# A change to a kernel

A Trainium2 kernel in Tile. Each change is traced through the code before it is run; then its result is given, and at the end why.

## The inputs

From the reference program:

~~~python
D_MODEL = 1024
BATCH = 1
SEQ = 1024
DEPTH = 1
MIX_WIDTH = D_MODEL
ATT_WIDTH = MIX_WIDTH // 2
GMLP_WIDTH = MIX_WIDTH - ATT_WIDTH
ATT_HEAD_DIM = 64
N_ATT_HEADS = ATT_WIDTH // ATT_HEAD_DIM
N_GMLP_GROUPS = 8
GMLP_GROUP_DIM = GMLP_WIDTH // N_GMLP_GROUPS
CHUNK = 128
Q_BLOCK = 128
D_FF = 2816
CONV_WIDTH = 3
EPS = 1e-6
Q_END = ATT_WIDTH
K_END = 2 * ATT_WIDTH
V_END = 3 * ATT_WIDTH
U_END = V_END + GMLP_WIDTH
G_END = U_END + GMLP_WIDTH
IN_COLS = G_END + N_ATT_HEADS
kernel_name = "fox_gmlp_convffn_hybrid"
_drawn_inputs = setup_inputs
def setup_inputs(seed: int = 0) -> dict:
    key = jax.random.key(seed)
    ks = jax.random.split(key, 16)
    f32 = jnp.float32
    x = jax.random.normal(ks[0], (BATCH, SEQ, D_MODEL), f32)
    norm_mix_g = 1.0 + 0.02 * jax.random.normal(ks[1], (DEPTH, D_MODEL), f32)
    w_in = jax.random.normal(ks[2], (DEPTH, D_MODEL, IN_COLS), f32) * D_MODEL ** -0.5
    b_forget = 2.0 + 0.5 * jax.random.normal(ks[3], (DEPTH, N_ATT_HEADS), f32)
    gmlp_norm_g = 1.0 + 0.02 * jax.random.normal(ks[4], (DEPTH, GMLP_WIDTH), f32)
    w_spatial = jax.random.normal(ks[5], (DEPTH, N_GMLP_GROUPS, CHUNK, CHUNK), f32) * CHUNK ** -0.5
    b_spatial = 1.0 + 0.1 * jax.random.normal(ks[6], (DEPTH, N_GMLP_GROUPS, CHUNK), f32)
    w_out = jax.random.normal(ks[7], (DEPTH, MIX_WIDTH, D_MODEL), f32) * MIX_WIDTH ** -0.5
    norm_ffn_g = 1.0 + 0.02 * jax.random.normal(ks[8], (DEPTH, D_MODEL), f32)
    w_up = jax.random.normal(ks[9], (DEPTH, D_MODEL, 2 * D_FF), f32) * D_MODEL ** -0.5
    conv_w = jax.random.normal(ks[10], (DEPTH, CONV_WIDTH, 2 * D_FF), f32) * CONV_WIDTH ** -0.5
    conv_b = 0.01 * jax.random.normal(ks[11], (DEPTH, 2 * D_FF), f32)
    w_down = jax.random.normal(ks[12], (DEPTH, D_FF, D_MODEL), f32) * D_FF ** -0.5
    norm_final_g = 1.0 + 0.02 * jax.random.normal(ks[13], (D_MODEL,), f32)
    return {"x": x, "norm_mix_g": norm_mix_g, "w_in": w_in, "b_forget": b_forget,
            "gmlp_norm_g": gmlp_norm_g, "w_spatial": w_spatial, "b_spatial": b_spatial,
            "w_out": w_out, "norm_ffn_g": norm_ffn_g, "w_up": w_up, "conv_w": conv_w,
            "conv_b": conv_b, "w_down": w_down, "norm_final_g": norm_final_g}
def setup_inputs(seed=0):
    import zlib
    import numpy as np
    out = dict(_drawn_inputs(seed))
    spreads = {}
    factors = {'norm_mix_g': 3.543,
     'gmlp_norm_g': 8.0,
     'norm_ffn_g': 4.552,
     'conv_b': 22.153,
     'norm_final_g': 7.537}
    for name, (base, spread) in spreads.items():
        noise = np.random.default_rng([zlib.crc32(name.encode()), seed]).standard_normal(out[name].shape)
        drawn = base * np.exp(spread * noise) if base else spread * noise
        out[name] = __import__('jax').numpy.asarray(drawn.astype(out[name].dtype))
    for name, factor in factors.items():
        out[name] = (out[name] * factor).astype(out[name].dtype)
    return out
~~~

## The kernel

This version passes the check below.

~~~python
from contextlib import ExitStack
import concourse.bass as bass
import concourse.tile as tile
from concourse import mybir
from concourse.masks import make_identity
from concourse._compat import with_exitstack
F32 = mybir.dt.float32
F32R = mybir.dt.float32r
BF16 = mybir.dt.bfloat16
AF = mybir.ActivationFunctionType
ALU = mybir.AluOpType
AX = mybir.AxisListType
P = 128
EPS = 1e-6
BIG = 3.0e38
NFF = 22
C_G1, C_G2, C_GF, C_BS, C_CW = 0, 8, 16, 24, 32
C_CB = C_CW + 44 * 3
C_N = C_CB + 44
@with_exitstack
def block_kernel(ctx: ExitStack, tc: tile.TileContext, xT, xtok, wtm, wqk, wf, cpk, bfv,
                 ggain, wsp, wout, wup, wdn, outT):
    nc = tc.nc
    act, dve, pool, pe, sp = nc.scalar, nc.vector, nc.gpsimd, nc.tensor, nc.sync
    cst = ctx.enter_context(tc.tile_pool(name="cst", bufs=1))
    sml = ctx.enter_context(tc.tile_pool(name="sml", bufs=8))
    big = ctx.enter_context(tc.tile_pool(name="big", bufs=1))
    drm = ctx.enter_context(tc.tile_pool(name="drm", bufs=1, space=bass.MemoryType.DRAM))
    psd = ctx.enter_context(tc.tile_pool(name="psd", bufs=2, space=bass.MemoryType.PSUM))
    psb = ctx.enter_context(tc.tile_pool(name="psb", bufs=4, space=bass.MemoryType.PSUM))
    uid = [0]
    def nm(s):
        uid[0] += 1
        return f"{s}_{uid[0]}"
    BUFS = {"x1": 4, "x2": 4, "t3": 1, "t2": 1, "t01": 1, "pt": 3, "V": 4, "H": 4, "G": 4, "A": 2,
            "whl": 2, "raw": 3}
    def sb(tag, shape, dt=F32):
        return big.tile(shape, dt, tag=tag, bufs=BUFS[tag], name=nm(tag))
    def bank():
        return psb.tile([P, 512], F32, tag="b", name=nm("pb"))
    def dbl():
        return psd.tile([P, 1024], F32, tag="d", name=nm("pd"))
    def f32(ap):
        return ap.bitcast(F32)
    cp = cst.tile([P, C_N], F32, name="cp")
    sp.dma_start(out=cp, in_=cpk)
    g1 = cp[:, C_G1:C_G1 + 8]
    g2 = cp[:, C_G2:C_G2 + 8]
    gf = cp[:, C_GF:C_GF + 8]
    bs = cp[:, C_BS:C_BS + 8]
    eps = cst.tile([P, 1], F32, name="eps")
    one = cst.tile([P, 1], F32, name="one")
    lim = cst.tile([P, 1], F32, name="lim")
    dve.memset(eps, EPS)
    dve.memset(one, 1.0)
    dve.memset(lim, BIG)
    ident = cst.tile([P, P], F32, name="ident")
    make_identity(nc, ident)
    identb = cst.tile([P, P], BF16, name="identb")
    dve.tensor_copy(identb, ident)
    maskb = cst.tile([P, P], BF16, name="maskb")
    pool.memset(maskb, 0.0)
    pool.affine_select(out=maskb, in_=maskb, pattern=[[-1, P]], compare_op=ALU.is_ge,
                       fill=BIG, base=0, channel_multiplier=1)
    ones = cst.tile([P, P], F32R, name="ones")
    pool.memset(f32(ones), 1.0)
    bf_sb = cst.tile([8, 1], F32, name="bf_sb")
    rstd1 = cst.tile([P, 8], F32, name="rstd1")
    ss1 = cst.tile([P, 8], F32, name="ss1")
    ncq = cst.tile([P, 8, 8], F32, name="ncq")
    qd = drm.tile([8, 2, 64, 1024], F32, name="qd")
    kd = drm.tile([8, 2, 64, 1024], F32, name="kd")
    rbd = drm.tile([8, P], F32, name="rbd")
    ncd = drm.tile([8, 1024], F32, name="ncd")
    XTAG = [("x1", "x1"), ("x1", "x1"), ("x2", "x2"), ("x2", "x2"), ("t3",), ("t2",), ("t01", "pt"), ("pt", "pt")]
    def xtile(k):
        if len(XTAG[k]) == 1:
            t = sb(XTAG[k][0], [P, 2, 1024], F32R)
            return t[:, 0, :], t[:, 1, :]
        return tuple(sb(g, [P, 1024], F32R) for g in XTAG[k])
    X = [None] * 8
    def load_x(k):
        xr = sb("raw", [P, 1024])
        X[k] = xtile(k)
        parts = [(0, 512), (512, 1024)] if k == 0 else [(0, 1024)]
        for a, b in parts:
            sp.dma_start(out=xr[:, a:b], in_=xT[k * P:(k + 1) * P, a:b])
        for a, b in parts:
            act.activation(X[k][0][:, a:b], xr[:, a:b], AF.Copy, scale=g1[:, k:k + 1])
            dve.scalar_tensor_tensor(out=X[k][1][:, a:b], in0=xr[:, a:b], scalar=g1[:, k:k + 1],
                                     in1=f32(X[k][0][:, a:b]), op0=ALU.mult, op1=ALU.subtract)
    def split_w(src, hl, hi_eng="act", lo_eng="dve"):
        h, l = hl
        if hi_eng == "act":
            act.copy(h, src)
        elif hi_eng == "pool":
            pool.tensor_copy(h, src)
        else:
            dve.tensor_copy(h, src)
        eng = dve if lo_eng == "dve" else pool
        eng.tensor_tensor(out=l, in0=src, in1=f32(h), op=ALU.subtract)
    def tm_block(bi, first, evac):
        d0, d1 = dbl(), dbl()
        banks = [bank() for _ in range(4)] + [d0[:, 0:512], d0[:, 512:1024],
                                              d1[:, 0:512], d1[:, 512:1024]]
        for kk in range(4):
            if first:
                load_x(2 * kk)
            wr = sb("raw", [P, 2, 512])
            whl = sb("whl", [P, 2, 2, 512], F32R)
            if first and kk == 0:
                for j in range(2):
                    sp.dma_start(out=wr[:, j, :], in_=wtm[bi, kk, :, j, :])
                    split_w(wr[:, j, :], (whl[:, 0, j, :], whl[:, 1, j, :]))
            else:
                sp.dma_start(out=wr, in_=wtm[bi, kk])
                split_w(wr, (whl[:, 0], whl[:, 1]))
            if first:
                load_x(2 * kk + 1)
            for j in range(2):
                k = 2 * kk + j
                for tt in range(8):
                    xs = slice(tt * P, (tt + 1) * P)
                    pe.matmul(banks[tt], X[k][0][:, xs], whl[:, 0, j, :], start=(k == 0), stop=False)
                    pe.matmul(banks[tt], X[k][0][:, xs], whl[:, 1, j, :], start=False, stop=False)
                    pe.matmul(banks[tt], X[k][1][:, xs], whl[:, 0, j, :], start=False, stop=(k == 7))
        for tt in range(8):
            evac(tt, banks[tt])
    def rstd_pass():
        for c in range(4):
            xa = sb("A", [P, 2, 1024])
            sp.dma_start(out=xa, in_=xtok[2 * c * P:(2 * c + 2) * P, :].rearrange("(j p) d -> p j d", p=P))
            for j in range(2):
                tt = 2 * c + j
                act.activation(xa[:, j, :], xa[:, j, :], AF.Square, accum_out=ss1[:, tt:tt + 1])
        act.activation(rstd1, ss1, AF.Sqrt, bias=eps[:, 0:1], scale=1.0 / 1024)
        dve.reciprocal(rstd1, rstd1)
    vgt = []
    def evac_vg(tt, ps):
        if tt % 4 == 0:
            vgt.append(sb("G", [P, 4, 512]))
        act.activation(vgt[tt // 4][:, tt % 4, :], ps, AF.Gelu_apprx_tanh, scale=rstd1[:, tt:tt + 1])
    ut = []
    def evac_u(tt, ps):
        if tt % 4 == 0:
            ut.append(sb("A", [P, 4, 512]))
        act.activation(ut[tt // 4][:, tt % 4, :], ps, AF.Gelu_apprx_tanh, scale=rstd1[:, tt:tt + 1])
    V = []
    def evac_v(tt, ps):
        if tt % 2 == 0:
            V.append(sb("V", [P, 2, 8, 2, 64], F32R))
        v = V[tt // 2]
        p3 = ps.rearrange("p (h d) -> p h d", h=8)
        act.activation(v[:, tt % 2, :, 0, :], p3, AF.Copy, scale=rstd1[:, tt:tt + 1])
        dve.scalar_tensor_tensor(out=v[:, tt % 2, :, 1, :], in0=p3, scalar=rstd1[:, tt:tt + 1],
                                 in1=f32(v[:, tt % 2, :, 0, :]), op0=ALU.mult, op1=ALU.subtract)
    pend = []
    tm_block(0, True, lambda tt, ps: pend.append((tt, ps)))
    rstd_pass()
    for tt, ps in pend:
        evac_vg(tt, ps)
    vgs = [None] * 4
    def gate_norm():
        gms = cst.tile([P, 64], F32, name="gms")
        gg = sb("raw", [P, 512])
        sp.dma_start(out=gg, in_=ggain.to_broadcast((P, 512)))
        for hf in range(2):
            sq = sb("G", [P, 4, 512])
            pool.tensor_tensor(out=sq, in0=vgt[hf], in1=vgt[hf], op=ALU.mult)
            dve.tensor_reduce(out=gms[:, hf * 32:(hf + 1) * 32],
                              in_=sq.rearrange("p t (g d) -> p (t g) d", d=64), axis=AX.X, op=ALU.add)
        act.activation(gms, gms, AF.Sqrt, bias=eps[:, 0:1], scale=1.0 / 64)
        dve.reciprocal(gms, gms)
        for c in range(4):
            vgs[c] = sb("H", [P, 2, 2, 8, 64], F32R)
        for hf in range(2):
            v3 = vgt[hf].rearrange("p t (g d) -> p (t g) d", d=64)
            dve.tensor_tensor(out=v3, in0=v3,
                              in1=gms[:, hf * 32:(hf + 1) * 32].unsqueeze(2).to_broadcast((P, 32, 64)),
                              op=ALU.mult)
            pool.tensor_tensor(out=vgt[hf], in0=vgt[hf], in1=gg.unsqueeze(1).to_broadcast((P, 4, 512)),
                               op=ALU.mult)
            for c in range(4):
                src = vgt[hf][:, :, c * P:(c + 1) * P].rearrange("p t (g d) -> p g t d", g=2)
                h = vgs[c][:, 0, :, hf * 4:hf * 4 + 4, :]
                l = vgs[c][:, 1, :, hf * 4:hf * 4 + 4, :]
                act.copy(h, src)
                dve.tensor_tensor(out=l, in0=src, in1=f32(h), op=ALU.subtract)
    gate_norm()
    tm_block(1, False, evac_u)
    rb = sb("G", [P, 1024])
    pst = bank()
    pe.transpose(pst[0:8, 0:P], rstd1, ident)
    rbt = sb("raw", [8, P])
    dve.tensor_copy(rbt, pst[0:8, 0:P])
    sp.dma_start(out=rbd, in_=rbt)
    sp.dma_start(out=rb, in_=rbd.rearrange("a b -> (a b)").unsqueeze(0).to_broadcast((P, 1024)))
    tm_block(2, False, evac_v)
    def forget():
        wf_sb = sb("raw", [P, 8, 8])
        sp.dma_start(out=wf_sb, in_=wf)
        sp.dma_start(out=bf_sb, in_=bfv)
        wf_hl = sb("raw", [P, 8, 64], F32R)
        pool.memset(f32(wf_hl), 0.0)
        dve.tensor_copy(wf_hl[:, :, 0:8], wf_sb)
        dve.tensor_tensor(out=wf_hl[:, :, 32:40], in0=wf_sb, in1=f32(wf_hl[:, :, 0:8]), op=ALU.subtract)
        z = sb("raw", [8, 1024])
        e = sb("raw", [8, 1024])
        for hf in range(2):
            ts_ = slice(hf * 512, hf * 512 + 512)
            ps = bank()
            for k in range(8):
                for s in range(2):
                    pe.matmul(ps[0:64, :], wf_hl[:, k, :], X[k][s][:, ts_], start=(k == 0 and s == 0),
                              stop=(k == 7 and s == 1))
            act.copy(z[:, ts_], ps[32:40, :])
            dve.tensor_tensor(out=z[:, ts_], in0=ps[0:8, :], in1=z[:, ts_], op=ALU.add)
        dve.tensor_tensor(out=z, in0=z, in1=rb[0:8, :], op=ALU.mult)
        dve.tensor_scalar(out=z, in0=z, scalar1=bf_sb[:, 0:1], scalar2=None, op0=ALU.add)
        dve.scalar_tensor_tensor(out=e, in0=z, scalar=-1.0, in1=z, op0=ALU.mult, op1=ALU.max)
        act.activation(e, e, AF.Exp, scale=-1.0)
        act.activation(e, e, AF.Ln, bias=one[0:8, 0:1])
        dve.tensor_scalar(out=z, in0=z, scalar1=-1.0, scalar2=0.0, op0=ALU.mult, op1=ALU.max)
        dve.tensor_tensor(out=z, in0=z, in1=e, op=ALU.add)
        dve.tensor_tensor_scan(out=e, data0=z, data1=z, initial=0.0, op0=ALU.add, op1=ALU.bypass)
        sp.dma_start(out=ncd, in_=e)
        ps = bank()
        for tt in range(8):
            pe.transpose(ps[:, tt * 8:(tt + 1) * 8], e[:, tt * P:(tt + 1) * P], ident[0:8, 0:8])
        dve.tensor_copy(ncq, ps[:, 0:64])
    forget()
    sgT = [None] * 4
    def spatial():
        wr = sb("raw", [P, 8, P])
        sp.dma_start(out=wr, in_=wsp)
        pool.affine_select(out=wr, in_=wr, pattern=[[0, 8], [1, P]], compare_op=ALU.is_ge,
                           fill=0.0, base=0, channel_multiplier=-1)
        ws = sb("whl", [P, 2, 8, P], F32R)
        split_w(wr, (ws[:, 0], ws[:, 1]))
        for g in range(8):
            c, j = g // 2, g % 2
            ps = bank()
            pe.matmul(ps, ws[:, 0, g, :], vgs[c][:, 0, j], start=True, stop=False)
            pe.matmul(ps, ws[:, 0, g, :], vgs[c][:, 1, j], start=False, stop=False)
            pe.matmul(ps, ws[:, 1, g, :], vgs[c][:, 0, j], start=False, stop=True)
            for hf in range(2):
                u3 = ut[hf][:, :, g * 64:(g + 1) * 64]
                dve.scalar_tensor_tensor(out=u3, in0=ps[:, hf * 256:(hf + 1) * 256].rearrange("p (t d) -> p t d", d=64),
                                         scalar=bs[:, g:g + 1], in1=u3, op0=ALU.add, op1=ALU.mult)
        for c in range(4):
            sgT[c] = sb("G", [P, 2, 1024], F32R)
            for hf in range(2):
                ps = bank()
                for t in range(4):
                    pe.transpose(ps[:, t * P:(t + 1) * P], ut[hf][:, t, c * P:(c + 1) * P], ident)
                o = slice(hf * 512, hf * 512 + 512)
                act.copy(sgT[c][:, 0, o], ps)
                dve.tensor_tensor(out=sgT[c][:, 1, o], in0=ps, in1=f32(sgT[c][:, 0, o]), op=ALU.subtract)
    def qk_proj(p):
        for w in range(2):
            wr = sb("raw", [P, 1024])
            sp.dma_start(out=wr, in_=wqk[2 * p + w])
            whl = sb("whl", [P, 2, 1024], F32R)
            split_w(wr, (whl[:, 0], whl[:, 1]))
            ps = dbl()
            for k in range(8):
                ks = slice(k * P, (k + 1) * P)
                for wi, xi in ((0, 0), (0, 1), (1, 0)):
                    for hf in range(2):
                        o = slice(hf * 512, hf * 512 + 512)
                        pe.matmul(ps[:, o], whl[:, wi, ks], X[k][xi][:, o], start=(k == 0 and wi == 0 and xi == 0),
                                  stop=(k == 7 and wi == 1))
            st = sb("H", [P, 2, 1024])
            dve.scalar_tensor_tensor(out=st[:, 1, :], in0=ps, scalar=(-0.125 if w == 0 else 1.0), in1=rb,
                                     op0=ALU.mult, op1=ALU.mult)
            act.copy(st[:, 0, :].bitcast(F32R), st[:, 1, :])
            pool.tensor_tensor(out=st[:, 1, :], in0=st[:, 1, :], in1=st[:, 0, :], op=ALU.subtract)
            dst = qd if w == 0 else kd
            for j in range(2):
                sp.dma_start(out=dst[2 * p + j].rearrange("s d t -> d s t"), in_=st[j * 64:(j + 1) * 64])
    qk_proj(0)
    spatial()
    for p in range(1, 4):
        qk_proj(p)
    attT = [None] * 4
    hT = [None] * 4
    TTAG = ["t01", "t01", "t2", "t3"]
    def att_head(h, order=(0, 1, 2, 3)):
        p, hh = h // 2, h % 2
        A, B = sb("x1", [P, 1024], F32R), sb("x1", [P, 1024], F32R)
        nck, B2 = sb("x2", [P, 1024]), sb("x2", [P, 1024], F32R)
        sp.dma_start(out=f32(A), in_=qd[h].rearrange("s d t -> (s d) t"))
        sp.dma_start(out=f32(B), in_=kd[h].rearrange("s d t -> (s d) t"))
        sp.dma_start(out=nck, in_=ncd[h:h + 1, :].to_broadcast((P, 1024)))
        sp.dma_start(out=f32(B2[0:64, :]), in_=kd[h, 1])
        sp.dma_start(out=f32(B2[64:128, :]), in_=kd[h, 0])
        if hh == 0:
            attT[p] = sb("A" if p < 2 else "G", [P, 2, 1024], F32R)
        po = None
        for i in order:
            w1, w2 = (2 * i + 1) * P, (2 * i + 2) * P
            tp = sb(TTAG[i], [P, w1 + w2])
            tj = (tp[:, 0:w1], tp[:, w1:w1 + w2])
            if i < 2:
                pd = dbl()
                pss = (pd[:, 0:512], pd[:, 512:1024])
            for jj in range(2):
                j = 2 * i + jj
                n = (j + 1) * P
                ps = pss[jj] if i < 2 else dbl()
                qs = slice(j * P, (j + 1) * P)
                t = tj[jj]
                pool.tensor_scalar(out=t, in0=nck[:, 0:n], scalar1=-1.0, scalar2=ncq[:, j, h:h + 1],
                                   op0=ALU.mult, op1=ALU.add)
                for c in range(0, n, 512):
                    e = min(n, c + 512)
                    last = e == n
                    pe.matmul(ps[:, c:e], A[:, qs], B[:, c:e], start=True, stop=False)
                    pe.matmul(ps[:, c:e], A[:, qs], B2[:, c:e], start=False, stop=not last)
                    if last:
                        pe.matmul(ps[:, n - P:n], identb, maskb, start=False, stop=True)
                mn = sml.tile([P, 1], F32, tag="mn", name=nm("mn"))
                rs = sml.tile([P, 1], F32, tag="rs", name=nm("rs"))
                dve.tensor_tensor_reduce(out=t, in0=ps[:, 0:n], in1=t, scale=1.0, scalar=lim[:, 0:1],
                                         op0=ALU.add, op1=ALU.min, accum_out=mn)
                act.activation(t, t, AF.Exp, bias=mn[:, 0:1], scale=-1.0, accum_out=rs)
                dve.reciprocal(rs, rs)
                pool.tensor_scalar(out=t, in0=t, scalar1=rs[:, 0:1], scalar2=1.0, op0=ALU.mult, op1=ALU.mult)
            if i % 2 == 0:
                po = bank()
            oc = (i % 2) * 256
            for k0 in range(0, 2 * i + 2, 2):
                pt = sb("pt", [P, 2, 512], F32R)
                ptr = bank()
                diag = k0 == 2 * i
                blocks = [(k0, 0, 0), (k0, 1, 128)] + ([(k0 + 1, 1, 256)] if diag else
                                                      [(k0 + 1, 0, 256), (k0 + 1, 1, 384)])
                w = 384 if diag else 512
                for k, jj, c in blocks:
                    pe.transpose(ptr[:, c:c + P], tj[jj][:, k * P:(k + 1) * P], ident)
                act.copy(pt[:, 0, 0:w], ptr[:, 0:w])
                dve.tensor_tensor(out=pt[:, 1, 0:w], in0=ptr[:, 0:w], in1=f32(pt[:, 0, 0:w]), op=ALU.subtract)
                for k in (k0, k0 + 1):
                    lhs = V[k // 2][:, k % 2, h, :, :].rearrange("p s d -> p (s d)")
                    half = k == 2 * i + 1
                    o = (k - k0) * 256
                    n = 128 if half else 256
                    oo = oc + (128 if half else 0)
                    for s in range(2):
                        pe.matmul(po[:, oo:oo + n], lhs, pt[:, s, o:o + n], start=(k == 0 and s == 0),
                                  stop=(s == 1 and half))
            if i % 2 == 1:
                hf = i // 2
                o = slice(hf * 512, hf * 512 + 512)
                r = slice(hh * 64, hh * 64 + 64)
                tm = sb("raw", [P, 512])
                act.copy(tm[r], po[64:128, :])
                dve.tensor_tensor(out=tm[r], in0=po[0:64, :], in1=tm[r], op=ALU.add)
                act.copy(attT[p][r, 0, o], tm[r])
                pool.tensor_tensor(out=attT[p][r, 1, o], in0=tm[r], in1=f32(attT[p][r, 0, o]), op=ALU.subtract)
    def sg_out(dp):
        wr = sb("raw", [P, 2, 512])
        sp.dma_start(out=wr, in_=wout[1, dp])
        whl = sb("whl", [P, 2, 2, 512], F32R)
        split_w(wr, (whl[:, 0], whl[:, 1]), "act", "pool")
        hT[dp] = sb("H", [P, 2, 1024])
        sp.dma_start(out=hT[dp], in_=xT[2 * dp * P:(2 * dp + 2) * P, :].rearrange("(j p) t -> p j t", p=P))
        for j in range(2):
            for hf in range(2):
                o = slice(hf * 512, hf * 512 + 512)
                ps = bank()
                for k in range(4):
                    ks = slice(k * P, (k + 1) * P)
                    pe.matmul(ps, whl[:, 0, j, ks], sgT[k][:, 0, o], start=(k == 0), stop=False)
                    pe.matmul(ps, whl[:, 0, j, ks], sgT[k][:, 1, o], start=False, stop=False)
                    pe.matmul(ps, whl[:, 1, j, ks], sgT[k][:, 0, o], start=False, stop=(k == 3))
                dve.tensor_tensor(out=hT[dp][:, j, o], in0=ps, in1=hT[dp][:, j, o], op=ALU.add)
    FILL = {}
    for h in range(8):
        att_head(h)
        if h == 3:
            for c in range(4):
                sg_out(c)
    xn = [None] * 8
    wo = []
    for dp in range(4):
        wr = sb("raw", [P, 2, 512])
        sp.dma_start(out=wr, in_=wout[0, dp])
        whl = sb("whl" if dp < 2 else "V", [P, 2, 2, 512], F32R)
        split_w(wr, (whl[:, 0], whl[:, 1]), "act", "pool")
        wo.append(whl)
    def row_rstd(acc, hl, rrow, n):
        act.copy(hl[0], acc)
        dve.tensor_tensor(out=hl[1], in0=acc, in1=f32(hl[0]), op=ALU.subtract)
        ps = bank()
        pe.matmul(ps[:, 0:n], ones, hl[0], start=True, stop=False)
        pe.matmul(ps[:, 0:n], ones, hl[1], start=False, stop=True)
        act.activation(rrow, ps[:, 0:n], AF.Sqrt, bias=eps[:, 0:1], scale=1.0 / 1024)
        dve.reciprocal(rrow, rrow)
    nt = sb("G", [P, 4, 512])
    nt2 = sb("G", [P, 4, 512], F32R)
    for hf in range(2):
        o = slice(hf * 512, hf * 512 + 512)
        acc = nt[:, hf, :]
        for D in range(8):
            dp, j = D // 2, D % 2
            ps = bank()
            for k in range(4):
                ks = slice(k * P, (k + 1) * P)
                pe.matmul(ps, wo[dp][:, 0, j, ks], attT[k][:, 0, o], start=(k == 0), stop=False)
                pe.matmul(ps, wo[dp][:, 0, j, ks], attT[k][:, 1, o], start=False, stop=False)
                pe.matmul(ps, wo[dp][:, 1, j, ks], attT[k][:, 0, o], start=False, stop=(k == 3))
            hv = hT[dp][:, j, o]
            dve.tensor_tensor(out=hv, in0=ps, in1=hv, op=ALU.add)
            if D == 0:
                act.activation(acc, hv, AF.Square)
            else:
                act.activation(nt[:, 2, :], hv, AF.Square)
                dve.tensor_tensor(out=acc, in0=acc, in1=nt[:, 2, :], op=ALU.add)
        rrow = nt[:, hf, :]
        row_rstd(acc, (nt2[:, 2 * hf, :], nt2[:, 2 * hf + 1, :]), rrow, 512)
        for D in range(8):
            if hf == 0:
                xn[D] = xtile(D)
            hv = hT[D // 2][:, D % 2, o]
            tmp = sb("raw", [P, 512])
            dve.scalar_tensor_tensor(out=tmp, in0=hv, scalar=g2[:, D:D + 1], in1=rrow, op0=ALU.mult, op1=ALU.mult)
            act.copy(xn[D][0][:, o], tmp)
            eng = dve if D % 2 else pool
            eng.tensor_tensor(out=xn[D][1][:, o], in0=tmp, in1=f32(xn[D][0][:, o]), op=ALU.subtract)
    acts = [None] * NFF
    wds = [None] * NFF
    def up(i):
        ca = sb("A", [P, 2, 1024])
        whls = []
        for s in range(2):
            wr = sb("raw", [P, 1024])
            sp.dma_start(out=wr, in_=wup[i, s])
            whl = sb("V", [P, 2, 1024], F32R)
            split_w(wr, (whl[:, 0], whl[:, 1]), "act", "pool")
            whls.append(whl)
        pss = [dbl(), dbl()]
        def mm(s, k, hf):
            ks = slice(k * P, (k + 1) * P)
            o = slice(hf * 512, hf * 512 + 512)
            for wi, xi in ((0, 0), (0, 1), (1, 0)):
                pe.matmul(pss[s][:, o], whls[s][:, wi, ks], xn[k][xi][:, o], start=(k == 0 and wi == 0 and xi == 0),
                          stop=(k == 7 and wi == 1))
        def conv(s):
            ps = pss[s]
            ch = s * NFF + i
            c = ca[:, s, :]
            w = [cp[:, C_CW + ch * 3 + t:C_CW + ch * 3 + t + 1] for t in range(3)]
            act.activation(c, ps, AF.Identity, bias=cp[:, C_CB + ch:C_CB + ch + 1], scale=w[2])
            dve.scalar_tensor_tensor(out=c[:, 1:1024], in0=ps[:, 0:1023], scalar=w[1], in1=c[:, 1:1024],
                                     op0=ALU.mult, op1=ALU.add)
            dve.scalar_tensor_tensor(out=c[:, 2:1024], in0=ps[:, 0:1022], scalar=w[0], in1=c[:, 2:1024],
                                     op0=ALU.mult, op1=ALU.add)
        if i == 0:
            for hf in range(2):
                for s in range(2):
                    for k in range(8):
                        mm(s, k, hf)
            conv(0)
            conv(1)
        else:
            for s in range(2):
                for k in range(8):
                    for hf in range(2):
                        mm(s, k, hf)
                conv(s)
        act.activation(ca[:, 1, :], ca[:, 1, :], AF.Silu)
        dve.tensor_tensor(out=ca[:, 0, :], in0=ca[:, 0, :], in1=ca[:, 1, :], op=ALU.mult)
        a = sb("G", [P, 2, 1024], F32R)
        acts[i] = a
        split_w(ca[:, 0, :], (a[:, 0, :], a[:, 1, :]))
        wr = sb("raw", [P, 1024])
        sp.dma_start(out=wr, in_=wdn[i * P:(i + 1) * P, :])
        whl = sb("whl", [P, 2, 1024], F32R)
        split_w(wr, (whl[:, 0], whl[:, 1]), "act", "pool")
        wds[i] = whl
    def down(i0, hfs=(0, 1), after=None):
        ffs = (i0, i0 + 1)
        order = [(D, hf) for D in range(8) for hf in hfs]
        for D, hf in order:
            o = slice(hf * 512, hf * 512 + 512)
            ds_ = slice(D * P, (D + 1) * P)
            ps = bank()
            n = 0
            for f in ffs:
                for wi, xi in ((0, 0), (0, 1), (1, 0)):
                    pe.matmul(ps, wds[f][:, wi, ds_], acts[f][:, xi, o], start=(n == 0), stop=(n == 5))
                    n += 1
            hv = hT[D // 2][:, D % 2, o]
            dve.tensor_tensor(out=hv, in0=ps, in1=hv, op=ALU.add)
            if after is not None:
                after(D, hf, hv)
    up(0)
    up(1)
    for g in range(NFF // 2):
        if g + 1 < NFF // 2:
            up(2 * g + 2)
        if g < NFF // 2 - 1:
            down(2 * g)
            up(2 * g + 3)
    nt = sb("V", [P, 4, 512])
    nt2 = sb("V", [P, 4, 512], F32R)
    for hf in range(2):
        o = slice(hf * 512, hf * 512 + 512)
        acc = nt[:, hf, :]
        def after(D, hf, hv):
            if D == 0:
                act.activation(acc, hv, AF.Square)
            else:
                act.activation(nt[:, 2, :], hv, AF.Square)
                dve.tensor_tensor(out=acc, in0=acc, in1=nt[:, 2, :], op=ALU.add)
        down(NFF - 2, (hf,), after)
        row_rstd(acc, (nt2[:, 2 * hf, :], nt2[:, 2 * hf + 1, :]), acc, 512)
        for D in range(8):
            hv = hT[D // 2][:, D % 2, o]
            dve.scalar_tensor_tensor(out=hv, in0=hv, scalar=gf[:, D:D + 1], in1=acc, op0=ALU.mult, op1=ALU.mult)
            sp.dma_start(out=outT[D * P:(D + 1) * P, o], in_=hv)
def layouts(inp):
    import numpy as np
    g = {n: np.asarray(a) for n, a in inp.items()}
    x = g["x"][0]
    w_in = g["w_in"][0]
    kp = w_in.reshape(8, P, 2568)
    tm = np.stack([kp[:, :, 2048:2560], kp[:, :, 1536:2048], kp[:, :, 1024:1536]])
    tm = tm.reshape(3, 4, 2, P, 512).transpose(0, 1, 3, 2, 4)
    qk = np.stack([kp[:, :, (b % 2) * 512 + (b // 2) * P:(b % 2) * 512 + (b // 2 + 1) * P] for b in range(8)])
    qk = qk.transpose(0, 2, 1, 3).reshape(8, P, 1024)
    wf = kp[:, :, 2560:2568].transpose(1, 0, 2)
    cw = g["conv_w"][0].reshape(3, 44, P).transpose(2, 1, 0).reshape(P, 132)
    cb = g["conv_b"][0].reshape(44, P).T
    col = lambda v: v.reshape(8, P).T
    cpk = np.concatenate([col(g["norm_mix_g"][0]), col(g["norm_ffn_g"][0]), col(g["norm_final_g"]),
                          g["b_spatial"][0].T, cw, cb], axis=1)
    wo = g["w_out"][0].reshape(2, 4, P, 4, 2, P).transpose(0, 3, 2, 4, 1, 5).reshape(2, 4, P, 2, 512)
    wu = g["w_up"][0].reshape(8, P, 2, NFF, P).transpose(3, 2, 1, 0, 4).reshape(NFF, 2, P, 1024)
    r = {"xT": x.T, "xtok": x, "wtm": tm, "wqk": qk, "wf": wf, "cpk": cpk,
         "bfv": g["b_forget"][0].reshape(8, 1), "ggain": g["gmlp_norm_g"][0].reshape(1, 512),
         "wsp": g["w_spatial"][0].transpose(2, 0, 1), "wout": wo, "wup": wu, "wdn": g["w_down"][0]}
    return {n: np.ascontiguousarray(a) for n, a in r.items()}
def kernel(**inputs):
    import numpy as np
    import concourse.bacc as bacc
    from concourse.bass_utils import run_bass_kernel_spmd
    arrays = layouts(inputs)
    nc = bacc.Bacc("TRN2", target_bir_lowering=False, num_devices=1)
    args = {n: nc.dram_tensor(n, a.shape, mybir.dt.from_np(a.dtype), kind="ExternalInput").ap()
            for n, a in arrays.items()}
    args["outT"] = nc.dram_tensor("outT", (1024, 1024), F32, kind="ExternalOutput").ap()
    with tile.TileContext(nc) as tc:
        block_kernel(tc, **args)
    r = run_bass_kernel_spmd(nc, [arrays], core_ids=[0])
    return np.ascontiguousarray(r.results[0]["outT"].T)[None]
~~~

## The check

Each version is built for the chip and then run in the instruction-level simulator with its race detector on. The run must end, and the outputs must be finite and agree with the reference within bounds. A version can fail by a data race, a semaphore race, a deadlock, NaN or inf, wrong values, a read of memory that it has not written, or a refusal by the build. The simulator fills memory that was never written with NaN and refuses most reads of bytes that still belong to an earlier tile. Tile gives a tile its slot at its first write; tiles of one tag take their slots in the order in which the code first writes them, while other ready work may be reordered; a deadlock over slots is found when the kernel is built. The race detector takes semaphore waits and drains, with what follows from them, as order. Queue order serves between TensorE's matmuls and transposes, except in the row-tile case below; on another engine it does not order a compute instruction's write after an earlier compute instruction's read, whatever the distance. It also counts as data races, when nothing orders them, two engines on one PSUM bank and 32-partition quadrant, reads included; two matmuls from different row tiles of one tiling mode into one bank and quadrant; and two Pool instructions in which different Q7 cores both read or both write the same 16 partitions, the cores being counted from each operand's start partition. A wait on an engine's compute instruction covers its earlier compute instructions. Most reads of SBUF or PSUM bytes last written under another tensor's name are refused, padding included.

## Change 1, to the kernel above

~~~diff
--- before.py
+++ after.py
@@ -23,7 +23,7 @@
     nc = tc.nc
     act, dve, pool, pe, sp = nc.scalar, nc.vector, nc.gpsimd, nc.tensor, nc.sync
     cst = ctx.enter_context(tc.tile_pool(name="cst", bufs=1))
-    sml = ctx.enter_context(tc.tile_pool(name="sml", bufs=8))
+    sml = ctx.enter_context(tc.tile_pool(name="sml", bufs=4))
     big = ctx.enter_context(tc.tile_pool(name="big", bufs=1))
     drm = ctx.enter_context(tc.tile_pool(name="drm", bufs=1, space=bass.MemoryType.DRAM))
     psd = ctx.enter_context(tc.tile_pool(name="psd", bufs=2, space=bass.MemoryType.PSUM))
@@ -32,7 +32,7 @@
     def nm(s):
         uid[0] += 1
         return f"{s}_{uid[0]}"
-    BUFS = {"x1": 4, "x2": 4, "t3": 1, "t2": 1, "t01": 1, "pt": 3, "V": 4, "H": 4, "G": 4, "A": 2,
+    BUFS = {"at": 3, "x1": 4, "x2": 4, "t3": 1, "t2": 1, "t01": 1, "pt": 3, "V": 4, "H": 4, "G": 4, "A": 2,
             "whl": 2, "raw": 3}
     def sb(tag, shape, dt=F32):
         return big.tile(shape, dt, tag=tag, bufs=BUFS[tag], name=nm(tag))
@@ -72,6 +72,7 @@
     kd = drm.tile([8, 2, 64, 1024], F32, name="kd")
     rbd = drm.tile([8, P], F32, name="rbd")
     ncd = drm.tile([8, 1024], F32, name="ncd")
+    rsd = drm.tile([8, 8, P], F32, name="rsd")
     XTAG = [("x1", "x1"), ("x1", "x1"), ("x2", "x2"), ("x2", "x2"), ("t3",), ("t2",), ("t01", "pt"), ("pt", "pt")]
     def xtile(k):
         if len(XTAG[k]) == 1:
@@ -283,6 +284,7 @@
     for p in range(1, 4):
         qk_proj(p)
     attT = [None] * 4
+    attF = [None] * 4
     hT = [None] * 4
     TTAG = ["t01", "t01", "t2", "t3"]
     def att_head(h, order=(0, 1, 2, 3)):
@@ -295,7 +297,8 @@
         sp.dma_start(out=f32(B2[0:64, :]), in_=kd[h, 1])
         sp.dma_start(out=f32(B2[64:128, :]), in_=kd[h, 0])
         if hh == 0:
-            attT[p] = sb("A" if p < 2 else "G", [P, 2, 1024], F32R)
+            attF[p] = sb("H", [P, 2, 1024])
+        rs = sml.tile([P, 8], F32, tag="rs", name=nm("rs"))
         po = None
         for i in order:
             w1, w2 = (2 * i + 1) * P, (2 * i + 2) * P
@@ -320,12 +323,9 @@
                     if last:
                         pe.matmul(ps[:, n - P:n], identb, maskb, start=False, stop=True)
                 mn = sml.tile([P, 1], F32, tag="mn", name=nm("mn"))
-                rs = sml.tile([P, 1], F32, tag="rs", name=nm("rs"))
                 dve.tensor_tensor_reduce(out=t, in0=ps[:, 0:n], in1=t, scale=1.0, scalar=lim[:, 0:1],
                                          op0=ALU.add, op1=ALU.min, accum_out=mn)
-                act.activation(t, t, AF.Exp, bias=mn[:, 0:1], scale=-1.0, accum_out=rs)
-                dve.reciprocal(rs, rs)
-                pool.tensor_scalar(out=t, in0=t, scalar1=rs[:, 0:1], scalar2=1.0, op0=ALU.mult, op1=ALU.mult)
+                act.activation(t, t, AF.Exp, bias=mn[:, 0:1], scale=-1.0, accum_out=rs[:, j:j + 1])
             if i % 2 == 0:
                 po = bank()
             oc = (i % 2) * 256
@@ -353,11 +353,21 @@
                 hf = i // 2
                 o = slice(hf * 512, hf * 512 + 512)
                 r = slice(hh * 64, hh * 64 + 64)
-                tm = sb("raw", [P, 512])
-                act.copy(tm[r], po[64:128, :])
-                dve.tensor_tensor(out=tm[r], in0=po[0:64, :], in1=tm[r], op=ALU.add)
-                act.copy(attT[p][r, 0, o], tm[r])
-                pool.tensor_tensor(out=attT[p][r, 1, o], in0=tm[r], in1=f32(attT[p][r, 0, o]), op=ALU.subtract)
+                act.copy(attF[p][r, 0, o], po[64:128, :])
+                dve.tensor_tensor(out=attF[p][r, 0, o], in0=po[0:64, :], in1=attF[p][r, 0, o], op=ALU.add)
+        ptr = bank()
+        rt = sb("raw", [8, P])
+        pe.transpose(ptr[0:8, 0:P], rs, ident)
+        dve.reciprocal(rt, ptr[0:8, 0:P])
+        sp.dma_start(out=rsd[h], in_=rt)
+        sp.dma_start(out=attF[p][hh * 64:hh * 64 + 64, 1, :],
+                     in_=rsd[h].rearrange("a b -> (a b)").unsqueeze(0).to_broadcast((64, 1024)))
+        if hh == 1:
+            attT[p] = sb("A" if p < 2 else "G", [P, 2, 1024], F32R)
+            f = attF[p]
+            pool.tensor_tensor(out=f[:, 0, :], in0=f[:, 0, :], in1=f[:, 1, :], op=ALU.mult)
+            act.copy(attT[p][:, 0, :], f[:, 0, :])
+            pool.tensor_tensor(out=attT[p][:, 1, :], in0=f[:, 0, :], in1=f32(attT[p][:, 0, :]), op=ALU.subtract)
     def sg_out(dp):
         wr = sb("raw", [P, 2, 512])
         sp.dma_start(out=wr, in_=wout[1, dp])
@@ -378,9 +388,8 @@
     FILL = {}
     for h in range(8):
         att_head(h)
-        if h == 3:
-            for c in range(4):
-                sg_out(c)
+    for c in range(4):
+        sg_out(c)
     xn = [None] * 8
     wo = []
     for dp in range(4):
~~~

### Trace

**Step 1. Hunks in order.**
- `sml` goes from `bufs=8` to `bufs=4`, for tags `mn` and `rs`.
- `BUFS` gains `"at": 3`.
- New DRAM tile `rsd`, [8, 8, 128].
- New list `attF`.
- `att_head`: at `hh == 0`, `attT[p]` (tag A or G) is replaced by `attF[p]` (tag H, [P,2,1024], 8 KiB per partition). One `rs` [P,8] serves a whole head.
- The row loop: `rs` per row block, its reciprocal and the pool multiply of `t` go. `accum_out=rs[:, j:j + 1]`.
- Evacuation: `tm` (raw) goes, and the sums land in `attF[p][r, 0, o]`. The end of the head adds a bank `ptr`, a raw tile `rt`, a transpose, a reciprocal and two DMAs. At `hh == 1` it adds `attT[p]` (tag A for p<2, G for p=2,3), a pool multiply, a copy and a subtract.
- `sg_out(0..3)` moves from after head 3 to after head 7.

**Step 2. `sml` and `BUFS`.** Tag `mn` has a tile per row block, read by its own Exp. Four slots let block 4 wait for block 0's Exp, which depends on nothing later. `rs` has one tile per head, released by the transpose. Nothing calls `sb("at", ...)`, so the new entry allocates nothing. The pool's slots shrink from sixteen small ones to eight, with `rs` at 32 bytes, so space does not grow.

**Step 3. Does the deferred normalisation give the same numbers?** Before, `t` was divided by its row sum ahead of the product with V. Now the product is multiplied by the reciprocal afterwards. For token j*128+q the sum is in `rs[q, j]`. The transpose gives `ptr[j, q]`, `rt` holds its reciprocal, and `rsd[h]` flattened runs over j*128+q, which is the token axis of `attF`. Rows `hh*64` to `hh*64+63` of half 1 receive head h's row. Exp is taken relative to the row extreme `mn`, so the sum includes a term of 1 and stays finite. The values agree.

**Step 4. Written before read, and legality.** `order` is (0,1,2,3), so j covers 0..7 and all eight columns of `rs` are written before the transpose. Head 2p fills rows 0..63 of both halves of `attF[p]` and head 2p+1 fills rows 64..127, before the full-width multiply. The added pool operations have SBUF operands only. The reciprocal reads PSUM on VectorE, which the Trainium skill's PSUM page allows. The transpose takes F32 `rs` and `ident` into PSUM partitions 0..7. `dve.tensor_tensor(... in0=po[0:64, :], in1=attF[p][r, 0, o])` has one PSUM input and one SBUF input, so the single-PSUM-input rule holds.

**Step 5. Tag H by hand, 4 slots.** First writes in code order: `vgs[0..3]`, eight `st`, then `attF[0]`, `attF[1]`, `attF[2]`, `attF[3]`, then `hT[0]` to `hT[3]`. The `st` tiles end with their DMAs to `qd`/`kd`, so four slots serve the four `attF`. `attF[0]` and `attF[1]` end in heads 1 and 3, after
`pool.tensor_tensor(out=attT[p][:, 1, :], in0=f[:, 0, :], ...)`. Their two slots can pass to `hT[0]` and `hT[1]`. `hT[2]` needs `attF[2]` or `attF[3]` to end. What do those wait for? Both are read by `act.copy(attT[p][:, 0, :], f[:, 0, :])` and by the subtract after it, so each needs its `attT[p]` to have a slot.

**Step 6. Tag A, 2 slots.** `ut[0]` and `ut[1]` end in `spatial`, whose last reads are transposes. `attT[0]` and `attT[1]` take the two slots in heads 1 and 3. That part closes: the transposes depend on no attention work.

**Step 7. Tag G by hand, 4 slots.** First writes: `vgt[0]`, `vgt[1]`, two `sq`, `rb`, `sgT[0..3]`, then `attT[2]` (head 5), `attT[3]` (head 7), then `nt`, `nt2`. `vgt` and `sq` end in `gate_norm`. `rb` ends at `qk_proj(3)`, and `sgT[3]` takes its slot then. So all four slots hold `sgT[0..3]` when `attT[2]` wants its first write. Who frees them? The only readers of `sgT` are the matmuls in `sg_out`:
`pe.matmul(ps, whl[:, 0, j, ks], sgT[k][:, 0, o], ...)` with k over 0..3 in every dp, j, hf. Each `sgT[k]` is therefore live until the last group of `sg_out(3)`, dp=3, j=1, hf=1. In the old order `sg_out(0..3)` stood after head 3, before head 4 asked for `attT[2]`. Now it stands after head 7.

**Step 8. Can reordering bring `sg_out(3)` forward?** Its matmuls do not depend on attention data, so ready work could be pulled ahead. The limits are banks and `hT`. Each `sg_out(dp)` has four groups, each in a fresh `bank()`, released by
`dve.tensor_tensor(out=hT[dp][:, j, o], in0=ps, in1=hT[dp][:, j, o], op=ALU.add)`.
- dp=0 and dp=1: `hT[0]`, `hT[1]` can have slots, so their eight groups can drain.
- dp=2: `hT[2]` has no slot (step 5). The four groups can fill the four `b` banks, but none can be drained.
- dp=3: its first group needs a fifth bank. It never comes, so the last reads of `sgT` never happen.

The `psd` banks cannot stand in, as the tag differs. Taking `attF[3]`'s slot for `hT[2]` does not help either: `attT[3]` is also tag G and comes behind `attT[2]`.

**Step 9. The cycle.** `attT[2]` waits for a `sgT` release. That waits for the last group of `sg_out(3)`. That waits for banks held by `sg_out(2)`, whose adds wait for `hT[2]`. `hT[2]` waits for `attF[2]` or `attF[3]` to be released, and each of those waits for its `attT` tile in G. No timing opens it.

**Step 10. Remaining places.** `rt` in raw is released by its DMA to `rsd`, and the read of `rsd[h]` is a tracked dependency on the write. `whl` for `sg_out` rotates over 2 slots, each ending with that dp's matmuls, and adds nothing of its own. The removed reciprocal and multiply of `t` took their waits with them; the transposes now depend directly on Exp. None of these fails earlier.

**Step 11. Weighing.** Values, operands and space show no fault. The slot cycle through G, H and `b` holds on every schedule and is found at build time, before any simulation. The forecast is a deadlock over slots, caused by `sg_out` moving behind heads 5 and 7 while `attF` holds the H slots.

Verdict before the run: it deadlocks (chance of passing: 3 in 100).

### Result

The version deadlocked.

~~~text
DeadlockException: Deadlock detected!
Tile G_435_2852 (needed by I-2854, InstTensorCopy from kernel.py::369) is waiting for a slot of tag 'G' of pool 'big' (bufs=4); all of that tag's slots are held by G_112_1149, G_115_1164, G_118_1179, G_121_1194.
Tile H_548_3416 (needed by I-3417, InstDMACopy from kernel.py::377) is waiting for a slot of tag 'H' of pool 'big' (bufs=4); all of that tag's slots are held by H_344_2436, H_440_2865, H_534_3290, H_541_3353.
Tile pb_556_3481 (needed by I-3482, InstMatmult from kernel.py::384) is waiting for a slot of tag 'b' of pool 'psb' (bufs=4); all of that tag's slots are held by pb_549_3418, pb_550_3432, pb_551_3446, pb_552_3460.
Tile whl_563_3544 (needed by I-3545, InstTensorCopy from kernel.py::96) is waiting for a slot of tag 'whl' of pool 'big' (bufs=2); all of that tag's slots are held by whl_554_3476, whl_561_3539.
If the tiles on a line above must be live at the same time, raise bufs= for their tag or give some of them another tag.
  line 563, in kernel: with tile.TileContext(nc) as tc:
~~~

## Trying a fix

Step 9 found this cycle: `G_435_2852` is `attT[2]`, waiting on the four `sgT` tiles; `H_548_3416` is `hT[2]`; `pb_556_3481` and `whl_563_3544` queue behind it in `sg_out`. Repair: `sg_out` goes before head 4, and `attF[2]`, `attF[3]` leave H to the lasting `hT` tiles.

~~~diff
--- before.py
+++ after.py
@@ -298,5 +298,5 @@
         sp.dma_start(out=f32(B2[64:128, :]), in_=kd[h, 0])
         if hh == 0:
-            attF[p] = sb("H", [P, 2, 1024])
+            attF[p] = sb("H" if p < 2 else "G", [P, 2, 1024])
         rs = sml.tile([P, 8], F32, tag="rs", name=nm("rs"))
         po = None
@@ -389,6 +389,7 @@
     for h in range(8):
         att_head(h)
-    for c in range(4):
-        sg_out(c)
+        if h == 3:
+            for c in range(4):
+                sg_out(c)
     xn = [None] * 8
     wo = []
~~~

After head 3, `attF[0]` and `attF[1]` have ended, so H holds exactly `hT[0..3]`, and `sg_out(3)` frees all four `sgT`. G then carries `attF[2]`, `attT[2]`, `attF[3]`, `attT[3]`; both `attF` end before `nt` and `nt2` need slots, so four suffice. Tile sizes and slot counts stay as they are, so space does not grow. The remaining risk is a fault in the new `rs` transpose or the `rsd` round trip, never yet simulated; it looks small. Chance of passing: 91 in 100.

The patched version passed the check.

The run confirms that the two edits together, the tag of `attF` and the place of `sg_out`, open the slot circle; neither was run alone, nor was the patched version run on a chip. The patch cures the fault and keeps the deferred normalisation. It gives up the late place of `sg_out`, and `attF[2]` and `attF[3]` now wait for `sgT` slots. The try wrongly puts `whl_563_3544` in `sg_out`: it is the `whl` tile of `wo[1]`, behind those of `sg_out(3)` and `wo[0]`.

## Why change 1 failed

The deciding rule comes from the check: tiles of one tag are first written in the order of the code, and a deadlock over slots is found at build. Before the change, `sg_out` stood after head 3, so the last reads of `sgT` came before `attT[2]` asked for a slot, and no `attF` tile shared tag H with the lasting `hT` tiles.

On a chip. The build stops while the instructions are being ordered, so no program exists and nothing reaches a chip.

The trace in hindsight. Steps 5, 7, 8 and 9 decided it, and the message names the holders they predicted.

Step 7 is false in "The only readers of `sgT` are the matmuls in `sg_out`": `dve.tensor_tensor(out=sgT[c][:, 1, o], in0=ps, in1=f32(sgT[c][:, 0, o]), op=ALU.subtract)` in `spatial` reads it too. That read is earlier, so the last use stays in `sg_out(3)`.

The result settles step 8's question whether reordering could bring `sg_out(3)` forward. It does not test the values argued in step 3; the patched version, which keeps the deferred normalisation, passed.

To carry over. When a block that holds the last reads of a tag's tiles is moved later, list each tag's live tiles between the old and new place, and follow every needed tile through slots and PSUM banks to see whether its release depends on the tile that waits. Do this above all where the same change adds long-lived tiles to a tag the moved block uses.
